# Moving the first two high/low splits of the dense expert weights from the start of the expert phase into the tail of routing, on ScalarE and VectorE

A Trainium2 kernel in raw Bass, reviewed for correctness before it was run.

## The reference

~~~python
import jax, jax.numpy as jnp
from jax import lax
import numpy as np
D_MODEL = 1024
BATCH = 1
SEQ = 128
DEPTH = 2
DEC_BATCH = 1
DEC_SEQ = 512
PAST_LEN = 128
GRID_W = 64
N_MIXERS = 2
N_ATTN_LAYERS = (DEPTH + N_MIXERS - 1) // N_MIXERS
N_POOL_LAYERS = DEPTH // N_MIXERS
N_HEADS = 8
N_KV_HEADS = 2
HEAD_DIM = 128
GROUP = N_HEADS // N_KV_HEADS
QKV_DIM = (N_HEADS + 2 * N_KV_HEADS) * HEAD_DIM
ROPE_AXIS_DIM = HEAD_DIM // 2
ROPE_THETA = 10000.0
Q_BLOCK = 128
POOL_WINDOWS = (2, 4, 8, 16)
N_POOL_GROUPS = 4
POOL_GROUP_DIM = D_MODEL // N_POOL_GROUPS
PEER_HEADS = 8
PEER_N_KEYS = 128
PEER_N_EXPERTS = PEER_N_KEYS * PEER_N_KEYS
PEER_TOPK = 16
PEER_QUERY_DIM = 256
PEER_HALF = PEER_QUERY_DIM // 2
PEER_BLOCK = 128
EPS = 1e-6
kernel_name = "hybrid_dit_gqa_pool_peer_step"
def rmsnorm(x, g):
    xf = x.astype(jnp.float32)
    y = xf * lax.rsqrt(jnp.mean(xf * xf, axis=-1, keepdims=True) + EPS)
    return y.astype(x.dtype) * g
def adaln(cond, w, b):
    m = jax.nn.silu(cond) @ w + b
    return jnp.split(m, 6, axis=-1)
def modulate(x, g, shift, scale):
    return rmsnorm(x, g) * (1.0 + scale) + shift
def grid_rope_tables(n):
    rows = n // GRID_W
    row = jnp.repeat(jnp.arange(rows), GRID_W).astype(jnp.float32)
    col = jnp.tile(jnp.arange(GRID_W), rows).astype(jnp.float32)
    half = ROPE_AXIS_DIM // 2
    inv = jnp.power(ROPE_THETA, -jnp.arange(half, dtype=jnp.float32) / half)
    ar = row[:, None] * inv[None, :]
    ac = col[:, None] * inv[None, :]
    return (jnp.cos(ar), jnp.sin(ar), jnp.cos(ac), jnp.sin(ac))
def rotate(x, cos, sin):
    half = x.shape[-1] // 2
    cos = cos[:, None, :].astype(x.dtype)
    sin = sin[:, None, :].astype(x.dtype)
    x1, x2 = x[..., :half], x[..., half:]
    return jnp.concatenate([x1 * cos - x2 * sin, x1 * sin + x2 * cos], axis=-1)
def apply_rope2d(x, tables):
    cr, sr, cc, sc = tables
    return jnp.concatenate([rotate(x[..., :ROPE_AXIS_DIM], cr, sr),
                            rotate(x[..., ROPE_AXIS_DIM:], cc, sc)], axis=-1)
def qkv_proj(h, w_qkv, q_g, k_g):
    b, s, _ = h.shape
    qkv = h @ w_qkv
    nq = N_HEADS * HEAD_DIM
    nk = N_KV_HEADS * HEAD_DIM
    q = qkv[..., :nq].reshape(b, s, N_HEADS, HEAD_DIM)
    k = qkv[..., nq:nq + nk].reshape(b, s, N_KV_HEADS, HEAD_DIM)
    v = qkv[..., nq + nk:].reshape(b, s, N_KV_HEADS, HEAD_DIM)
    return rmsnorm(q, q_g), rmsnorm(k, k_g), v
def block_attention(q, k, v):
    b, s = q.shape[:2]
    nb = s // Q_BLOCK
    qb = q.reshape(b, nb, Q_BLOCK, N_KV_HEADS, GROUP, HEAD_DIM).transpose(1, 0, 2, 3, 4, 5)
    scale = HEAD_DIM ** -0.5
    def one(qi):
        sc = jnp.einsum('bqkgd,btkd->bkgqt', qi, k).astype(jnp.float32) * scale
        p = jax.nn.softmax(sc, axis=-1).astype(v.dtype)
        return jnp.einsum('bkgqt,btkd->bqkgd', p, v)
    o = lax.map(one, qb)
    return o.transpose(1, 0, 2, 3, 4, 5).reshape(b, s, N_HEADS * HEAD_DIM)
def pool_mixer(h, w, scale):
    b, s, _ = h.shape
    hf = h.astype(jnp.float32)
    t = jnp.arange(s)
    outs = []
    for j, win in enumerate(POOL_WINDOWS):
        xg = hf[..., j * POOL_GROUP_DIM:(j + 1) * POOL_GROUP_DIM]
        cs = jnp.concatenate([jnp.zeros((b, 1, POOL_GROUP_DIM), jnp.float32), jnp.cumsum(xg, axis=1)], axis=1)
        lo = jnp.clip(t - win // 2, 0, s)
        hi = jnp.clip(t + win // 2, 0, s)
        mean = (cs[:, hi] - cs[:, lo]) / (hi - lo).astype(jnp.float32)[None, :, None]
        outs.append((mean - xg).astype(h.dtype) @ w[j])
    return jnp.concatenate(outs, axis=-1) * scale
def peer(h, wq, keys, u, v):
    b, s, d = h.shape
    x = h.reshape(-1, d)
    t = x.shape[0]
    q = (x @ wq).reshape(t, PEER_HEADS, 2, PEER_HALF)
    sc = jnp.einsum('thpc,hpnc->thpn', q, keys).astype(jnp.float32)
    s_top, i_top = lax.top_k(sc, PEER_TOPK)
    cand = (s_top[:, :, 0, :, None] + s_top[:, :, 1, None, :]).reshape(t, PEER_HEADS, PEER_TOPK * PEER_TOPK)
    cs, ci = lax.top_k(cand, PEER_TOPK)
    i1 = jnp.take_along_axis(i_top[:, :, 0], ci // PEER_TOPK, axis=-1)
    i2 = jnp.take_along_axis(i_top[:, :, 1], ci % PEER_TOPK, axis=-1)
    idx = i1 * PEER_N_KEYS + i2
    g = jax.nn.softmax(cs, axis=-1).astype(h.dtype)
    nb = t // PEER_BLOCK
    xb = x.reshape(nb, PEER_BLOCK, d)
    ib = idx.reshape(nb, PEER_BLOCK, PEER_HEADS, PEER_TOPK)
    gb = g.reshape(nb, PEER_BLOCK, PEER_HEADS, PEER_TOPK)
    def one(args):
        xi, ii, gi = args
        a = jnp.einsum('thkd,td->thk', u[ii], xi)
        act = jax.nn.gelu(a, approximate=False) * gi
        return jnp.einsum('thk,thkd->td', act, v[ii])
    out = lax.map(one, (xb, ib, gb))
    return out.reshape(b, s, d)
def setup_inputs(seed: int = 0) -> dict:
    key = jax.random.key(seed)
    ks = jax.random.split(key, 24)
    f32 = jnp.float32
    nrm = lambda k, shp: jax.random.normal(k, shp, f32)
    return {
        "x_prompt": nrm(ks[0], (BATCH, SEQ, D_MODEL)),
        "x_sample": nrm(ks[1], (DEC_BATCH, DEC_SEQ, D_MODEL)),
        "cache_k": nrm(ks[2], (DEC_BATCH, N_ATTN_LAYERS, PAST_LEN, N_KV_HEADS, HEAD_DIM)),
        "cache_v": nrm(ks[3], (DEC_BATCH, N_ATTN_LAYERS, PAST_LEN, N_KV_HEADS, HEAD_DIM)),
        "c": nrm(ks[4], (DEC_BATCH, D_MODEL)),
        "c_ctx": nrm(ks[5], (D_MODEL,)),
        "ada_w": nrm(ks[6], (DEPTH, D_MODEL, 6 * D_MODEL)) * (0.5 * D_MODEL ** -0.5),
        "ada_b": nrm(ks[7], (DEPTH, 6 * D_MODEL)) * 0.02,
        "norm_mix_g": 1.0 + 0.1 * nrm(ks[8], (DEPTH, D_MODEL)),
        "norm_ffn_g": 1.0 + 0.1 * nrm(ks[9], (DEPTH, D_MODEL)),
        "final_norm_g": 1.0 + 0.1 * nrm(ks[10], (D_MODEL,)),
        "attn_w_qkv": nrm(ks[11], (N_ATTN_LAYERS, D_MODEL, QKV_DIM)) * D_MODEL ** -0.5,
        "attn_q_norm_g": 1.0 + 0.1 * nrm(ks[12], (N_ATTN_LAYERS, HEAD_DIM)),
        "attn_k_norm_g": 1.0 + 0.1 * nrm(ks[13], (N_ATTN_LAYERS, HEAD_DIM)),
        "attn_w_o": nrm(ks[14], (N_ATTN_LAYERS, N_HEADS * HEAD_DIM, D_MODEL)) * (N_HEADS * HEAD_DIM) ** -0.5,
        "pool_w": nrm(ks[15], (N_POOL_LAYERS, N_POOL_GROUPS, POOL_GROUP_DIM, POOL_GROUP_DIM)) * POOL_GROUP_DIM ** -0.5,
        "pool_scale": 1.0 + 0.1 * nrm(ks[16], (N_POOL_LAYERS, D_MODEL)),
        "peer_wq": nrm(ks[17], (DEPTH, D_MODEL, PEER_HEADS * PEER_QUERY_DIM)) * D_MODEL ** -0.5,
        "peer_keys": nrm(ks[18], (DEPTH, PEER_HEADS, 2, PEER_N_KEYS, PEER_HALF)) * PEER_HALF ** -0.5,
        "peer_u": nrm(ks[19], (DEPTH, PEER_N_EXPERTS, D_MODEL)) * D_MODEL ** -0.5,
        "peer_v": nrm(ks[20], (DEPTH, PEER_N_EXPERTS, D_MODEL)),
    }
def reference(x_prompt, x_sample, cache_k, cache_v, c, c_ctx, ada_w, ada_b, norm_mix_g, norm_ffn_g,
              final_norm_g, attn_w_qkv, attn_q_norm_g, attn_k_norm_g, attn_w_o, pool_w, pool_scale,
              peer_wq, peer_keys, peer_u, peer_v):
    x = x_prompt
    new_k_list = []
    new_v_list = []
    for i in range(DEPTH):
        sh1, sc1, g1, sh2, sc2, g2 = adaln(c_ctx, ada_w[i], ada_b[i])
        h = modulate(x, norm_mix_g[i], sh1, sc1)
        j = i // N_MIXERS
        if i % N_MIXERS == 0:
            q, k, v = qkv_proj(h, attn_w_qkv[j], attn_q_norm_g[j], attn_k_norm_g[j])
            new_k_list.append(k)
            new_v_list.append(v)
            mix = block_attention(q, k, v) @ attn_w_o[j]
        else:
            mix = pool_mixer(h, pool_w[j], pool_scale[j])
        x = x + g1 * mix
        h = modulate(x, norm_ffn_g[i], sh2, sc2)
        x = x + g2 * peer(h, peer_wq[i], peer_keys[i], peer_u[i], peer_v[i])
    y_prompt = rmsnorm(x, final_norm_g)
    new_k = jnp.stack(new_k_list, axis=1)
    new_v = jnp.stack(new_v_list, axis=1)
    x = x_sample
    tables = grid_rope_tables(x_sample.shape[1])
    for i in range(DEPTH):
        sh1, sc1, g1, sh2, sc2, g2 = [m[:, None, :] for m in adaln(c, ada_w[i], ada_b[i])]
        h = modulate(x, norm_mix_g[i], sh1, sc1)
        j = i // N_MIXERS
        if i % N_MIXERS == 0:
            q, k, v = qkv_proj(h, attn_w_qkv[j], attn_q_norm_g[j], attn_k_norm_g[j])
            q = apply_rope2d(q, tables)
            k = apply_rope2d(k, tables)
            k_all = jnp.concatenate([cache_k[:, j], k], axis=1)
            v_all = jnp.concatenate([cache_v[:, j], v], axis=1)
            mix = block_attention(q, k_all, v_all) @ attn_w_o[j]
        else:
            mix = pool_mixer(h, pool_w[j], pool_scale[j])
        x = x + g1 * mix
        h = modulate(x, norm_ffn_g[i], sh2, sc2)
        x = x + g2 * peer(h, peer_wq[i], peer_keys[i], peer_u[i], peer_v[i])
    y_sample = rmsnorm(x, final_norm_g)
    return (y_prompt, y_sample, new_k, new_v)
_drawn_inputs = setup_inputs
def setup_inputs(seed=0):
    import zlib
    import numpy as np
    out = dict(_drawn_inputs(seed))
    spreads = {}
    factors = {'attn_q_norm_g': 2.679}
    for name, (base, spread) in spreads.items():
        noise = np.random.default_rng([zlib.crc32(name.encode()), seed]).standard_normal(out[name].shape)
        drawn = base * np.exp(spread * noise) if base else spread * noise
        out[name] = __import__('jax').numpy.asarray(drawn.astype(out[name].dtype))
    for name, factor in factors.items():
        out[name] = (out[name] * factor).astype(out[name].dtype)
    return out
~~~

## The kernel before

This version passed the check below.

Parts that the change does not touch are left out, as marked.

~~~python
from contextlib import ExitStack
import numpy as np
import concourse.bass as bass
from concourse import mybir
ALU = mybir.AluOpType
ACT = mybir.ActivationFunctionType
AX = mybir.AxisListType
F32 = mybir.dt.float32
U32 = mybir.dt.uint32
P = 128
D = 1024
K = D // P
DEPTH = 2
TS, TP = 512, 128
T = TS + TP
TILES = T // P
SEGS = ((0, TS), (TS, T))
NH, NKV, HD = 8, 2, 128
KT = (P + TS) // P
SCALE = HD ** -0.5
EPS = 1e-6
WINDOWS = (2, 4, 8, 16)
PH, NKEY, TOPK = 8, 128, 16
HP = 2 * PH
BLOCKS = ((0, 1, 16), (1, 2, 8), (3, 4, 4), (7, 9, 2))
CANDS = sum(n * w for _, n, w in BLOCKS)
NCAND = CANDS - 1
NE = NKEY * NKEY
CH = 512
NADA = 6 * D // CH
NMIX = 2 * D // CH
PAD = 8
PW = PAD + TS + 2 * PAD + TP + PAD
PSEG = ((PAD, PAD + TS), (3 * PAD + TS, 3 * PAD + T))
LOWEST = -3.0e38
GT = 2
DT = TILES - GT
TD = DT * P
NG = GT * P
RING = 8
GROUP = 8
GROUPS = NKEY // GROUP
ITERS = GROUPS // 2
ROWS = NG // ITERS
PER = ROWS // GROUP
PAIRS = NKEY // 2
TB = 64
HOT = 4
SLOTS = 4
HALF = PH // 2
UNITS = 2 * TILES
CHUNKS = 4 * TILES
SCR = 3
ADA_AT = (1, 3, 3)
F32R = mybir.dt.float32r
O_C = 0
O_B = O_C + 2 * K
O_G = O_B + DEPTH * 6 * K
O_H = O_G + 5 * K
O_PS = O_H + 2
N_SMALL = O_PS + K
C_ID, C_ONE, C_ROT, C_IO, C_SEL = 0, P, 2 * P, 3 * P, 4 * P
C_TH = C_SEL + 2
C_RT = C_TH + TOPK
N_RT = sum(w - 1 for w in WINDOWS)
N_CONST = C_RT + N_RT
CG = 4
CW = P // CG
ADA_FIRST = [(0, j) for j in range(NMIX)]
ADA_MID = [(0, j) for j in range(NMIX, 5 * D // CH)]
ADA_LATER = [(0, j) for j in range(5 * D // CH, NADA)] + [(1, j) for j in range(NADA)]
# ... lines 72 to 135 left out
def build(nc, ins, outs):
    xT_d, small_d, const_d, trig_d, ck_d, cv_d, ada_d, qkv_d, wo_d, pw_d, wq_d, keys_d, u_d, v_d, uT_d, vP_d = ins
    y_d, nk_d, nv_d = outs
    ORDER = order_of_units()
    A, Dn, Tn, Mn = {}, {}, {}, {}
    BEFORE, R, R_END = {}, {}, {}
# ... lines 142 to 155 left out
    STORES, LAST_LOAD = {}, {}
# ... lines 157 to 168 left out
    CN = {c[0]: n for n, c in enumerate(chunks)}
    with ExitStack() as ctx:
        def sb(name, shape, dt=F32, where=None):
            return (where or ctx).enter_context(nc.sbuf_tensor(name, shape, dt))
        def sem(name):
            return ctx.enter_context(nc.semaphore(name))
        bankA = [ctx.enter_context(nc.psum_tensor(f"bankA{i}", [P, 1024], F32)) for i in range(2)]
        bankD = [ctx.enter_context(nc.psum_tensor(f"bankD{i}", [P, 1024], F32)) for i in range(2)]
        gates_d = nc.dram_tensor("gates_scratch", [TD // TB, P, NKEY, TB], F32).ap()
# ... lines 178 to 180 left out
        const = sb("const", [P, N_CONST])
        epsb = sb("epsb", [P, 1])
        rstd = sb("rstd", [P, TILES])
        cs = sb("cs", [P, K, CW])
# ... lines 185 to 188 left out
        aval = sb("aval", [P, NG])
        actg = sb("actg", [P, NG])
        a8 = sb("a8", [P, ROWS])
        idxc = sb("idxc", [P, 2, RING], U32)
# ... lines 193 to 198 left out
        with ExitStack() as front:
            std = sb("std", [P, T], where=front)
            keys = sb("keys", [P, HP, NKEY], where=front)
            adar = sb("adar", [P, 2, CH], where=front)
            wch = sb("wch", [P, 2, K * CH], where=front)
# ... lines 204 to 220 left out
            QT, OT = qT[:, 0:NH, :], qT[:, NH:2 * NH, :]
            PT = sq[:, :, :].rearrange("p k t -> p (k t)").rearrange("p (b j q) -> p b j q", b=2, j=KT)
            with ExitStack() as rt:
                gbuf = sb("gbuf", [P, 2, NKEY, TB], where=rt)
                hot = sb("hot", [P, SLOTS, 2, HOT, P], where=rt)
                mask = sb("mask", [P, 2, HALF, TOPK, TOPK], where=rt)
                sc = sb("sc", [P, SCR, 4, NKEY], where=rt)
                sc2 = sb("sc2", [P, 8, NKEY], where=rt)
                cand = sb("cand", [P, HALF, CANDS], where=rt)
                cand2 = sb("cand2", [P, HALF, CANDS], where=rt)
# ... lines 231 to 247 left out
            with ExitStack() as dn:
                uraw = sb("uraw", [P, 2, 2 * D], where=dn)
                vraw = sb("vraw", [P, 2, 2 * D], where=dn)
                hh = sb("hh", [P, K, TD], F32R, where=dn)
                hl = sb("hl", [P, K, TD], F32R, where=dn)
                htok = sb("htok", [P, GT, D], where=dn)
                uh = sb("uh", [P, 2, D], F32R, where=dn)
                ul = sb("ul", [P, 2, D], F32R, where=dn)
                vh = sb("vh", [P, 2, D], F32R, where=dn)
                vl = sb("vl", [P, 2, D], F32R, where=dn)
# ... lines 258 to 272 left out
        iotap = bankD[0][:, 512:512 + P]
        ytok = uraw[:, :, :].rearrange("p s d -> p (s d)")[:, 0:DT * D].rearrange("p (t d) -> p t d", d=D)
        abank = [bankA[0][:, 512 * i:512 * i + TD] for i in range(2)]
        ybank = [bankA[1], bankD[0], bankD[1]]
# ... lines 277 to 326 left out
        h_split = sem("h_split")
        uraw_ready = [sem(f"uraw_ready{i}") for i in range(2)]
        vraw_ready = [sem(f"vraw_ready{i}") for i in range(2)]
        gp_ready = [sem(f"gp_ready{i}") for i in range(2)]
        uh_ready = sem("uh_ready")
        ul_ready = sem("ul_ready")
        vh_ready = sem("vh_ready")
        vl_ready = sem("vl_ready")
        a_done = sem("a_done")
        gelu_ready = sem("gelu_ready")
        wm_ready = sem("wm_ready")
# ... lines 338 to 344 left out
        dense_begun = sem("dense_begun")
        act_passed = sem("act_passed")
        idx_ready = sem("idx_ready")
        idx_copied = sem("idx_copied")
# ... lines 349 to 358 left out
        def _(sp):
# ... lines 360 to 374 left out
            def load_u(L, p, slot):
                sp.dma_start(uraw[:, slot, :], uT_d[L, bass.ds(p, 1)].rearrange("o p n -> (o p) n")
                             ).then_inc(uraw_ready[slot], 16)
            def load_v(L, p, slot):
                sp.dma_start(vraw[:, slot, :], vP_d[L, bass.ds(p, 1)].rearrange("o p n -> (o p) n")
# ... lines 380 to 384 left out
            def expert_loads(L):
                def group(g, last=False):
                    for p in range(GROUP // 2):
                        q = g * GROUP + (2 * p + L * NKEY)
                        if not (last and p >= 2):
                            sp.wait_ge(ul_ready, q + (2 + 2))
                            load_u(L, g * (GROUP // 2) + (p + 2), p % 2)
                            sp.wait_ge(vl_ready, q + (2 + 2))
# ... lines 393 to 408 left out
            for i in range(2):
                sp.sem_inc(stored[i], 16)
            sp.dma_start(small[:, :], small_d).then_inc(small_ready, 16)
            for n, (name, last) in enumerate(chunks):
# ... lines 413 to 439 left out
                if n in LAST_LOAD:
                    L = LAST_LOAD[n]
# ... lines 442 to 450 left out
        def _(pool):
            pool.sem_inc(hotg_ready, 1)
            for L in range(DEPTH):
                if L == 1:
# ... lines 455 to 480 left out
                def scale_hot(t):
                    pool.wait_ge(pickT_ready, t + 1 + L * DT)
                    with pool.Fori(0, P // HOT // SLOTS) as k:
                        for b in range(SLOTS):
                            pool.wait_ge(hot_ready, (t + L * DT) * (P // HOT) + k * SLOTS + (b + 1))
                            pool.sem_inc(pool_passed, 1)
                            t0 = k * SLOTS * HOT + b * HOT
                            pool.tensor_tensor(
# ... lines 489 to 496 left out
                def gather_ring(table, i, it, g):
# ... lines 498 to 501 left out
                    pool.wait_ge(idx_copied, it * (ROWS // RING) + (g + 1))
                    pool.sem_inc(pool_passed, 1)
                    for j in range(RING):
                        pool.wait_ge(rows_free, it * ROWS + (g * RING + j + 1))
                        pool.sem_inc(pool_passed, 1)
                        gather(table, j, g)
                for s in range(UNITS - 1):
                    pick_keys(s)
                    if s in (2, 4, 6):
                        scale_hot(s // 2 - 1)
                pool.wait_ge(split_h, L + 1)
                pool.tensor_tensor(hl[:, :, :], hT[:, :, 0:TD], hh[:, :, :].bitcast(F32), ALU.subtract
                                   ).then_inc(h_split, 1)
                pool.wait_ge(h_split, L + 1)
                pool.wait_ge(htok_full, (L + 1) * GT)
                pool.wait_ge(r_full, R_END[L])
                pool.wait_ge(idx_ready, (L + 1) * GT)
                with pool.Fori(0, ITERS) as i:
                    for g in range(ROWS // RING):
                        gather_ring(u_d, i, i + L * 2 * ITERS, g)
                with pool.Fori(0, ITERS) as i:
                    for g in range(ROWS // RING):
                        gather_ring(v_d, i, i + (L * 2 + 1) * ITERS, g)
        @block.scalar
        def _(act):
            act.wait_ge(small_ready, 16)
            act.wait_ge(cs_zeroed, 1)
            act.activation(cs[:, :, 0:2], small[:, O_C:O_C + 2 * K].rearrange("p (k c) -> p k c", c=2),
                           ACT.Silu).then_inc(cond_ready, 1)
            def turn_and_score(u):
                L = u // CHUNKS
                act.wait_ge(qT_full, u + 1)
                act.copy(qTt[:, :], turned[L]).then_inc(qT_copied, 1)
                if u >= SCR:
                    act.wait_ge(sc_used, u - SCR + 1)
                act.wait_ge(sc_full, u + 1)
                act.copy(sc[:, u % SCR, :, :], scored[L].rearrange("p (c n) -> p c n", n=NKEY)).then_inc(sc_copied, 1)
            def exponent(L, t):
                act.wait_ge(gexp_in, L * TILES + t + 1)
                act.activation(gt[:, t % 2, :], gt[:, t % 2, :], ACT.Exp).then_inc(gexp_out, 1)
            def keep_gates(L, t):
                for half in range(2):
                    n0 = ((L * DT + t) * 2 + half) * (TB // HOT)
                    act.wait_ge(stored[half], 16 * (L * DT + t + 1))
                    with act.Fori(0, TB // HOT // 2) as k:
                        for b in range(2):
                            act.wait_ge(g_full, k * 2 + (n0 + b + 1 + SLOTS))
                            act.copy(gbuf[:, half, :, bass.ds(k * 2 * HOT + b * HOT, HOT)],
                                     bankD[1][:, b * 512:(b + 1) * 512].rearrange("p (t i) -> p i t", i=NKEY)
                                     ).then_inc(g_out, 1)
            def route(L):
                waiting = None
                for name in route_order(L):
                    kind = name[0]
                    if kind == "wq":
                        if waiting is not None:
                            turn_and_score(waiting)
                            if waiting == L * CHUNKS + 6:
                                exponent(L, 0)
                        n = R[name]
                        act.wait_ge(r_full, n + 1)
                        act.copy(qtok[:, :], ring[L][n % 2]).then_inc(r_free, 1)
                        waiting = (L * TILES + name[2]) * 4 + name[3]
                        continue
                    if kind == "ada":
                        n = R[name]
                        act.wait_ge(r_full, n + 1)
                        act.copy(adar[:, name[2] % 2, :], ring[L][n % 2]).then_inc(r_free, 1)
                    elif kind == "adat":
                        n = R[name]
                        act.wait_ge(r_full, n + 1)
                        j = name[2]
                        act.copy(mod[:, name[1], j // 2, 4 * (j % 2):4 * (j % 2) + 4, :],
                                 ring[L][n % 2][:, 0:8].rearrange("p (m c) -> p m c", c=2)).then_inc(r_free, 1)
                    if waiting is not None:
                        turn_and_score(waiting)
                        waiting = None
                    if kind == "gates":
                        exponent(L, name[2] + 1)
                        keep_gates(L, name[2])
                    elif kind == "htok":
                        act.wait_ge(stored[1], 16 * ((L + 1) * DT + 1))
                        act.copy(hh[:, :, :], hT[:, :, 0:TD]).then_inc(split_h, 1)
                        for j in range(GT):
                            act.wait_ge(htok_full, L * GT + j + 1)
                            act.copy(htok[:, j, :], htok_bank[L][j][:, :]).then_inc(htok_ready, 1)
                exponent(L, TILES - 1)
            def experts(L):
                def split_u(q, b, c, n):
                    act.wait_ge(a_done, q + 1)
                    act.sem_inc(act_passed, 1)
                    act.wait_ge(uraw_ready[b], n * 16 + 16)
                    act.copy(uh[:, c, :], uraw[:, b, c * D:(c + 1) * D]).then_inc(uh_ready, 1)
                def group(g, last=False):
                    for c in range(GROUP):
                        q = g * GROUP + (c + L * NKEY)
                        n = g * (GROUP // 4) + (c // 4 + L * (PAIRS // 2))
                        b = c // 2 % 2
                        act.wait_ge(wl_ready, q + 1)
                        act.sem_inc(act_passed, 1)
                        act.wait_ge(a_done, q + 3)
                        act.activation(wt[:, c % 2, :], abank[c % 2], ACT.Gelu).then_inc(gelu_ready, 1)
                        act.wait_ge(v_done, q + 1)
                        act.sem_inc(act_passed, 1)
                        act.wait_ge(vraw_ready[b], n * 16 + 16)
                        act.copy(vh[:, c % 2, :], vraw[:, b, c % 2 * D:(c % 2 + 1) * D]).then_inc(vh_ready, 1)
                        act.wait_ge(wm_ready, q + 5)
                        act.copy(wh[:, c % 2, :], wt[:, c % 2, :]).then_inc(wh_ready, 1)
                        if not (last and c >= GROUP - 2):
                            split_u(q + 2, 1 - b, c % 2, n + b)
                act.activation(actg[:, 0:1], epsb[:, 0:1], ACT.Gelu)
                for c in range(2):
                    split_u(L * NKEY + c, 0, c, L * (PAIRS // 2))
                act.wait_ge(dense_begun, L + 1)
                with act.Fori(0, ITERS) as g:
                    group(g)
                act.wait_ge(u_done, L + 1)
                act.activation(actg[:, :], aval[:, :], ACT.Gelu).then_inc(gelu_done, 1)
                with act.Fori(ITERS, GROUPS - 1) as g:
                    group(g)
                group(GROUPS - 1, last=True)
                act.wait_ge(v_done, (L + 1) * NKEY + 2)
                act.copy(ytok[:, 0, :], ybank[0][:, :]).then_inc(yt_act, 1)
                act.copy(ytok[:, 2, :], ybank[2][:, :]).then_inc(yt_act, 1)
            def shift(i):
                L, half = divmod(i, 2)
                for k in range(K):
                    act.wait_ge(scaled, i * K + k + 1)
                    dst = [pads[:, k, q0:q1] if i == 2 else hT[:, k, a:b] for (a, b), (q0, q1) in zip(SEGS, PSEG)]
                    for c, (a, b) in enumerate(SEGS):
                        last = act.activation(dst[c], hT[:, k, a:b], ACT.Identity,
                                              bias=mod[:, L, 3 * half, k, c:c + 1])
                    last.then_inc(h_ready, 1)
                act.sem_inc(a_free, 1)
            act.sem_inc(gelu_ready, 2)
            act.sem_inc(g_out, 2)
            for name, cls in ORDER:
                kind = name[0]
                if kind == "experts":
                    route(name[1])
                    experts(name[1])
# ... lines 643 to 646 left out
                if kind == "norm":
                    i = name[1]
                    if i == 0:
                        act.wait_ge(in_ready, 32)
                        act.wait_ge(step, 1)
                    act.activation(actg[:, 0:1], epsb[:, 0:1], ACT.Sqrt)
                    for k in range(K):
                        if i in (1, 3):
# ... lines 655 to 658 left out
                    act.wait_ge(a_full, n + 1)
                    act.copy(std[:, :], bank[:, 0:T]).then_inc(a_free, 1)
                    continue
                if kind == "nrow":
# ... lines 663 to 673 left out
                if kind == "ada":
                    act.copy(adar[:, name[2] % 2, :], bank[:, 0:CH]).then_inc(free, 1)
                elif kind == "adat":
                    L, j = name[1:]
                    act.copy(mod[:, L, j // 2, 4 * (j % 2):4 * (j % 2) + 4, :],
                             bank[:, 0:8].rearrange("p (m c) -> p m c", c=2)).then_inc(free, 1)
                elif kind == "proj":
                    b = name[1] % 2
                    act.activation(hsq[:, b, :], bank[:, 0:T], ACT.Square).then_inc(hsq_ready, 1)
                    act.copy(qraw[:, b, :], bank[:, 0:T]).then_inc(a_free, 1)
                elif kind == "hsum":
                    act.activation(hstd[:, name[1] % 2, :], bank[:, 0:T], ACT.Sqrt, bias=epsb[:, 0:1],
                                   scale=1.0 / HD).then_inc(a_free, 1)
                elif kind == "ntok":
                    act.activation(rstd[:, :], bank[:, 0:TILES], ACT.Sqrt, bias=epsb[:, 0:1],
                                   scale=1.0 / (CW * D)).then_inc(a_free, 1)
                elif kind == "v":
                    dst = vA[:, 1 + name[1], :] if name[1] < TILES - 1 else vP[:, :]
                    act.copy(dst, bank[:, 0:NKV * HD]).then_inc(a_free, 1)
                elif kind == "score":
                    b = name[1] % 2
                    w = KT * P if name[1] % TILES < TILES - 1 else P
                    act.activation(prob[:, b, 0:w], bank[:, 0:w], ACT.Exp, bias=smx[:, b, 1:2],
                                   scale=SCALE, accum_out=smx[:, b, 2:3]).then_inc(a_free, 1)
                elif kind == "pv":
                    act.copy(OT[:, name[1], :], bank[:, 0:T]).then_inc(m_free, 1)
        @block.vector
        def _(v):
# ... lines 702 to 812 left out
            def pooling():
                v.wait_ge(pads_zeroed, 1)
                edge = C_RT
                for j, win in enumerate(WINDOWS):
                    half = win // 2
                    v.wait_ge(h_ready, 2 * K + 2 * j + 2)
                    if j:
                        v.wait_ge(pooled_ready, j)
                    centre = pads[:, 2 * j:2 * j + 2, :]
                    s, w, d, cur = 1, PW, 0, centre
                    while s < win:
                        w -= s
                        then(v.tensor_tensor(win2[:, d, :, 0:w], cur[:, :, 0:w], cur[:, :, s:s + w], ALU.add))
                        s, d, cur = 2 * s, 1 - d, win2[:, d, :, :]
                    for a, b in PSEG:
                        sides = [(a - half, half, edge)]
                        if half > 1:
                            sides.append((b - win + 1, half - 1, edge + half))
                        for p0, n, c in sides:
                            last = v.tensor_tensor(cur[:, :, p0:p0 + n], cur[:, :, p0:p0 + n],
                                                   const[:, c:c + n].unsqueeze(1).to_broadcast([P, 2, n]), ALU.mult)
                    then(last)
                    edge += win - 1
                    for c, (a, b) in enumerate(SEGS):
                        q0, q1 = PSEG[c]
                        last = v.scalar_tensor_tensor(out=sq[:, 2 * j:2 * j + 2, a:b], in0=cur[:, :, q0 - half:q1 - half],
                                                      scalar=1.0 / win, in1=centre[:, :, q0:q1],
                                                      op0=ALU.mult, op1=ALU.subtract)
                    last.then_inc(pooled_ready, 1)
                    if j:
                        for m in (2 * j - 2, 2 * j - 1):
                            update(("pool", m), m, (1, 2))
                for m in (K - 2, K - 1):
                    update(("pool", m), m, (1, 2))
            def routing(L):
                by_tile = lambda x: x[:, :].rearrange("p (s t) -> p t s", t=GT)
                heads = lambda x: x.rearrange("p (h k) -> p h k", k=TOPK)
                def search(t, hf):
                    u0 = (L * TILES + t) * 4 + 2 * hf
                    s = L * UNITS + 2 * t + hf
                    for some in ((0,), (1,)) if t == 0 and hf == 0 else ((0, 1),):
                        sets = [(j, i, i % 2, 2 * j + i // 2) for j in some for i in range(4)]
                        for j in some:
                            v.wait_ge(sc_copied, u0 + j + 1)
                            for i in range(4):
                                last = v.max(top[:, i % 2, 2 * j + i // 2, 0:8], sc[:, (u0 + j) % SCR, i, :])
                        then(last)
                        for j, i, c, h in sets:
                            v.max_index(topi[:, c, h, 0:8], top[:, c, h, 0:8], sc[:, (u0 + j) % SCR, i, :])
                        for j, i, c, h in sets:
                            last = v.match_replace(out=sc2[:, 4 * j + i, :], in_to_replace=top[:, c, h, 0:8],
                                                   in_values=sc[:, (u0 + j) % SCR, i, :], imm_value=LOWEST)
                            if i == 3:
                                last.then_inc(sc_used, 1)
                        v.wait_ge(sc_used, u0 + some[-1] + 1)
                        for j, i, c, h in sets:
                            last = v.max(top[:, c, h, 8:16], sc2[:, 4 * j + i, :])
                        then(last)
                        for j, i, c, h in sets:
                            last = v.max_index(topi[:, c, h, 8:16], top[:, c, h, 8:16], sc2[:, 4 * j + i, :])
                    o = 0
                    for i0, ni, w in BLOCKS:
                        last = v.tensor_tensor(cand[:, :, o:o + ni * w].rearrange("p t (a b) -> p t a b", b=w),
# ... lines 876 to 882 left out
                    v.tensor_copy(topf[:, 0, :, 0:1], topi[:, 0, :, 0:1])
                    v.tensor_tensor(topf[:, 0, :, 1:TOPK], topi[:, 0, :, 1:TOPK], topi[:, 0, :, 0:TOPK - 1], ALU.subtract)
                    for h in range(HALF):
                        last = v.max(csv[:, h, 0:8], cand[:, h, 0:NCAND])
# ... lines 887 to 903 left out
                    last = v.tensor_tensor(heads(gt[:, t % 2, hf * n:(hf + 1) * n]), csv[:, :, :],
                                           csv[:, :, 0:1].to_broadcast([P, HALF, TOPK]), ALU.subtract)
                    if hf:
                        last.then_inc(gexp_in, 1)
# ... lines 908 to 928 left out
                def row_numbers(t):
                    i1, i2 = i12[:, t % 2, 0, :], i12[:, t % 2, 1, :]
                    v.wait_ge(mask_done, L * UNITS + 2 * t + 2)
                    then(v.tensor_scalar(i1, i1, float(L * NKEY), None, ALU.add))
                    v.scalar_tensor_tensor(out=by_tile(idx)[:, t - DT, :], in0=i1, scalar=float(NKEY), in1=i2,
                                           op0=ALU.mult, op1=ALU.add).then_inc(idx_ready, 1)
                def one_hots(t):
# ... lines 936 to 938 left out
                                  ).then_inc(pickT_ready, 1)
                    v.wait_ge(pickT_ready, t + 1 + L * DT)
                    with v.Fori(0, P // HOT // SLOTS) as k:
                        for b in range(SLOTS):
                            n = (t + L * DT) * (P // HOT) + k * SLOTS + b
                            t0 = k * SLOTS * HOT + b * HOT
                            v.wait_ge(g_full, n + 1)
                            v.sem_inc(dve_passed, 1)
                            v.tensor_tensor(
                                hot[:, b, :, :, :],
                                pickT[:, 0:2, bass.ds(t0, HOT)].unsqueeze(3).to_broadcast([P, 2, HOT, P]),
                                iotap.unsqueeze(1).unsqueeze(1).to_broadcast([P, 2, HOT, P]), ALU.is_equal
                            ).then_inc(hot_ready, 1)
                    v.wait_ge(hot_ready, (t + 1 + L * DT) * (P // HOT))
                if L == 0:
                    v.wait_ge(out_done, 32)
                v.memset(low4[:, :], TOPK - 1)
                then(v.tensor_copy(iotap, iota))
                for t in range(TILES):
                    search(t, 0)
                    if t:
                        normalise(t - 1)
                    if t == TILES - 1:
                        row_numbers(t - 1)
                    search(t, 1)
                    if 1 <= t <= DT:
                        one_hots(t - 1)
                for c in range(2):
                    last = v.tensor_tensor(mask[:, c, :, :, :], mask[:, c, :, :, :],
                                           topf[:, c, :, :].unsqueeze(2).to_broadcast([P, HALF, TOPK, TOPK]), ALU.mult)
                last.then_inc(mask_scaled, 1)
                v.wait_ge(mask_scaled, (L + 1) * UNITS)
                t = TILES - 1
                for c in range(2):
                    last = v.tensor_reduce(heads(i12[:, t % 2, c, HALF * TOPK:PH * TOPK]), mask[:, c, :, :, :], AX.X, ALU.add)
                last.then_inc(mask_done, 1)
                row_numbers(t)
                normalise(t)
                v.wait_ge(idx_ready, (L + 1) * GT)
                v.wait_ge(routed, (L + 1) * TILES)
            def experts(L):
                def split_u(q, b, c):
                    v.wait_ge(uh_ready, q + 1)
                    v.tensor_tensor(ul[:, c, :], uraw[:, b, c * D:(c + 1) * D], uh[:, c, :].bitcast(F32), ALU.subtract
                                    ).then_inc(ul_ready, 1)
                def u_row(g, r):
                    n = (g + L * 2 * ITERS) * (ROWS // RING) + r // RING
                    v.wait_ge(row_ready[r % RING], n * 16 + 16)
                    v.tensor_tensor_reduce(out=row_buf[r % RING], in0=row_buf[r % RING], in1=htok[:, r % GT, :],
                                           scale=1.0, scalar=0.0, op0=ALU.mult, op1=ALU.add,
                                           accum_out=a8[:, r:r + 1]).then_inc(rows_free, 1)
                def v_row(g, r):
                    it = g - ITERS + (L * 2 + 1) * ITERS
                    v.wait_ge(row_ready[r % RING], (it * (ROWS // RING) + r // RING) * 16 + 16)
                    v.wait_ge(rows_free, it * ROWS + (RING + r - 1))
                    v.scalar_tensor_tensor(out=acc[:, r % GT, :], in0=row_buf[r % RING], scalar=a8[:, r:r + 1],
                                           in1=acc[:, r % GT, :], op0=ALU.mult, op1=ALU.add).then_inc(rows_free, 1)
                def group(g, row, last=False):
                    for c in range(GROUP):
                        q = g * GROUP + (c + L * NKEY)
                        b = c // 2 % 2
                        v.wait_ge(gelu_ready, q + 3)
                        v.wait_ge(gp_ready[c // 4], (g + L * GROUPS) * 16 + 16)
                        w3 = wt[:, c % 2, :].rearrange("p (b t) -> p b t", t=TB)
                        v.tensor_tensor(w3, w3, gp[c // 4][:, :, c % 4, :], ALU.mult).then_inc(wm_ready, 1)
                        v.wait_ge(vh_ready, q + 1)
                        v.tensor_tensor(vl[:, c % 2, :], vraw[:, b, c % 2 * D:(c % 2 + 1) * D],
                                        vh[:, c % 2, :].bitcast(F32), ALU.subtract).then_inc(vl_ready, 1)
                        v.wait_ge(wh_ready, q + 1)
                        v.tensor_tensor(wl[:, c % 2, :], wt[:, c % 2, :], wh[:, c % 2, :].bitcast(F32), ALU.subtract
                                        ).then_inc(wl_ready, 1)
                        row(g, c * PER)
                        row(g, c * PER + 1)
                        if not (last and c >= GROUP - 2):
                            split_u(q + 2, 1 - b, c % 2)
                        row(g, c * PER + 2)
                        row(g, c * PER + 3)
                v.wait_ge(g_out, (L + 1) * DT * (P // HOT) + 2)
                v.sem_inc(dense_begun, 1)
                for c in range(2):
                    split_u(L * NKEY + c, 0, c)
                v.wait_ge(htok_ready, (L + 1) * GT)
                with v.Fori(0, ITERS) as g:
                    group(g, u_row)
                    v.wait_ge(rows_free, g * ROWS + (L * 2 * ITERS * ROWS + ROWS + RING))
                    v.tensor_copy(aval[:, bass.ds(g * ROWS, ROWS)], a8[:, :]).then_inc(step, 1)
                    v.wait_ge(step, g + (steps[0] + 1))
                    v.sem_inc(dve_passed, 1)
                steps[0] += ITERS
                v.sem_inc(u_done, 1)
                v.wait_ge(r_full, R_END[L])
                then(v.memset(acc[:, :, :], 0.0))
                v.wait_ge(gelu_done, L + 1)
                then(v.tensor_tensor(actg[:, :], actg[:, :], gate[:, :], ALU.mult))
                def v_group(g, last=False):
                    it = g - ITERS + (L * 2 + 1) * ITERS
                    v.wait_ge(rows_free, it * ROWS + RING)
                    i0 = (g - ITERS) * ROWS
                    v.tensor_copy(a8[:, :], actg[:, i0:i0 + ROWS] if last else actg[:, bass.ds(i0, ROWS)]
                                  ).then_inc(step, 1)
                    v.wait_ge(step, g - ITERS + (steps[0] + 1))
                    v.sem_inc(dve_passed, 1)
                    group(g, v_row, last)
                with v.Fori(ITERS, GROUPS - 1) as g:
                    v_group(g)
                v_group(GROUPS - 1, last=True)
                steps[0] += ITERS
                if L == 0:
                    modulation(0, 5, 6, ())
                    modulation(1, 0, 6, (0, 1))
                v.wait_ge(v_done, (L + 1) * NKEY + 2)
                v.tensor_copy(ytok[:, 1, :], ybank[1][:, :]).then_inc(yt_dve, 1)
                v.wait_ge(rows_free, RING + (L + 1) * 2 * NG)
                for m in range(K):
                    update(("ob", L, m), m, (L, 5))
            v.memset(cs[:, :, :], 0.0).then_inc(cs_zeroed, 1)
            then(v.memset(epsb[:, :], EPS))
            v.sem_inc(rows_free, RING)
            v.sem_inc(ul_ready, 2)
            v.sem_inc(vl_ready, 2)
            v.sem_inc(wl_ready, 2)
            v.sem_inc(wm_ready, 4)
            v.wait_ge(small_ready, 16)
            v.wait_ge(in_ready, 32)
# ... lines 1063 to 1074 left out
        def _(pe):
# ... lines 1076 to 1079 left out
            def turn(u):
                L = u // CHUNKS
# ... lines 1082 to 1087 left out
            def score(u):
                L = u // CHUNKS
# ... lines 1090 to 1167 left out
            def experts(L):
                def scan(q, c):
                    pe.wait_ge(gelu_ready, q + 1)
                    pe.wait_ge(ul_ready, q + 3)
                    for k in range(K):
                        hi, lo = uh[:, c, k * P:(k + 1) * P], ul[:, c, k * P:(k + 1) * P]
                        pe.matmul(abank[c], hi, hh[:, k, :], start=k == 0, stop=False)
                        pe.matmul(abank[c], hi, hl[:, k, :], start=False, stop=False)
                        last = pe.matmul(abank[c], lo, hh[:, k, :], start=False, stop=k == K - 1)
                    last.then_inc(a_done, 1)
                def spread(q, c, first, final):
                    pe.wait_ge(vl_ready, q + 3)
# ... lines 1180 to 1188 left out
                def group(g, first=False, last=False):
                    for c in range(GROUP):
                        q = g * GROUP + (c + L * NKEY)
                        if not (last and c == GROUP - 1):
                            scan(q + 1, (c + 1) % 2)
# ... lines 1194 to 1198 left out
                pe.wait_ge(htok_ready, (L + 1) * GT)
                scan(L * NKEY, 0)
                group(0, first=True)
                with pe.Fori(1, GROUPS - 1) as g:
                    group(g)
                group(GROUPS - 1, last=True)
            pe.sem_inc(g_full, SLOTS)
            pe.sem_inc(a_done, 2)
            pe.sem_inc(v_done, 2)
            for name, cls in ORDER:
                kind = name[0]
# ... lines 1210 to 1359 left out
def kernel(x_prompt, x_sample, cache_k, cache_v, c, c_ctx, ada_w, ada_b, norm_mix_g, norm_ffn_g,
# ... lines 1361 to 1382 left out
    wq = np.stack([rows(w, CH) for w in arr["peer_wq"]])
    keys = np.ascontiguousarray(arr["peer_keys"].reshape(DEPTH, HP, NKEY, P).transpose(0, 3, 1, 2))
    uT = np.ascontiguousarray(arr["peer_u"].reshape(DEPTH, PAIRS, 2, P, K, P).transpose(0, 1, 5, 2, 4, 3)
                              ).reshape(DEPTH, PAIRS, P, 2 * D)
    vP = np.ascontiguousarray(arr["peer_v"].reshape(DEPTH, PAIRS, 2, P, D).transpose(0, 1, 3, 2, 4)
                              ).reshape(DEPTH, PAIRS, P, 2 * D)
    ins = dict(xT=xT, small=small, const=const, trig=trig, ck=ck, cv=cv, ada=ada, qkv=qkv, wo=wo, pw=pw,
               wq=wq, keys=keys, u=arr["peer_u"], v=arr["peer_v"], uT=uT, vP=vP)
    outs = dict(yT=(P, K, T), nk=(P, NKV, P), nv=(P, NKV * HD))
    nc = _bacc.Bacc("TRN2", target_bir_lowering=False, num_devices=1)
    in_aps = [nc.dram_tensor("in_" + n, a.shape, F32, kind="ExternalInput").ap() for n, a in ins.items()]
    out_aps = [nc.dram_tensor("out_" + n, s, F32, kind="ExternalOutput").ap() for n, s in outs.items()]
# ... lines 1395 to 1401 left out
~~~

## The change

Before the dense expert loop can start, the first pair of expert weight rows must be split into a rounded high part `uh` and a remainder `ul`. The change does this at the end of routing: ScalarE makes `uh` after the `htok` copies and before the last tile's exponent, and VectorE makes `ul` before it finishes the last mask and softmax. TensorE can then start its first scans while VectorE is still closing the routing. A one-column Exp is issued before the split, as a table warm-up.

~~~diff
--- before.py
+++ after.py
@@ -527,8 +527,13 @@
             act.wait_ge(small_ready, 16)
             act.wait_ge(cs_zeroed, 1)
             act.activation(cs[:, :, 0:2], small[:, O_C:O_C + 2 * K].rearrange("p (k c) -> p k c", c=2),
                            ACT.Silu).then_inc(cond_ready, 1)
+            def split_u(q, b, c, n):
+                act.wait_ge(a_done, q + 1)
+                act.sem_inc(act_passed, 1)
+                act.wait_ge(uraw_ready[b], n * 16 + 16)
+                act.copy(uh[:, c, :], uraw[:, b, c * D:(c + 1) * D]).then_inc(uh_ready, 1)
             def turn_and_score(u):
                 L = u // CHUNKS
                 act.wait_ge(qT_full, u + 1)
                 act.copy(qTt[:, :], turned[L]).then_inc(qT_copied, 1)
@@ -584,15 +589,13 @@
                         act.copy(hh[:, :, :], hT[:, :, 0:TD]).then_inc(split_h, 1)
                         for j in range(GT):
                             act.wait_ge(htok_full, L * GT + j + 1)
                             act.copy(htok[:, j, :], htok_bank[L][j][:, :]).then_inc(htok_ready, 1)
+                act.activation(actg[:, 0:1], epsb[:, 0:1], ACT.Exp)
+                for c in range(2):
+                    split_u(L * NKEY + c, 0, c, L * (PAIRS // 2))
                 exponent(L, TILES - 1)
             def experts(L):
-                def split_u(q, b, c, n):
-                    act.wait_ge(a_done, q + 1)
-                    act.sem_inc(act_passed, 1)
-                    act.wait_ge(uraw_ready[b], n * 16 + 16)
-                    act.copy(uh[:, c, :], uraw[:, b, c * D:(c + 1) * D]).then_inc(uh_ready, 1)
                 def group(g, last=False):
                     for c in range(GROUP):
                         q = g * GROUP + (c + L * NKEY)
                         n = g * (GROUP // 4) + (c // 4 + L * (PAIRS // 2))
@@ -609,10 +612,8 @@
                         act.copy(wh[:, c % 2, :], wt[:, c % 2, :]).then_inc(wh_ready, 1)
                         if not (last and c >= GROUP - 2):
                             split_u(q + 2, 1 - b, c % 2, n + b)
                 act.activation(actg[:, 0:1], epsb[:, 0:1], ACT.Gelu)
-                for c in range(2):
-                    split_u(L * NKEY + c, 0, c, L * (PAIRS // 2))
                 act.wait_ge(dense_begun, L + 1)
                 with act.Fori(0, ITERS) as g:
                     group(g)
                 act.wait_ge(u_done, L + 1)
@@ -843,8 +844,12 @@
                         for m in (2 * j - 2, 2 * j - 1):
                             update(("pool", m), m, (1, 2))
                 for m in (K - 2, K - 1):
                     update(("pool", m), m, (1, 2))
+            def split_u(q, b, c):
+                v.wait_ge(uh_ready, q + 1)
+                v.tensor_tensor(ul[:, c, :], uraw[:, b, c * D:(c + 1) * D], uh[:, c, :].bitcast(F32), ALU.subtract
+                                ).then_inc(ul_ready, 1)
             def routing(L):
                 by_tile = lambda x: x[:, :].rearrange("p (s t) -> p t s", t=GT)
                 heads = lambda x: x.rearrange("p (h k) -> p h k", k=TOPK)
                 def search(t, hf):
@@ -963,8 +968,10 @@
                     search(t, 1)
                     if 1 <= t <= DT:
                         one_hots(t - 1)
                 for c in range(2):
+                    split_u(L * NKEY + c, 0, c)
+                for c in range(2):
                     last = v.tensor_tensor(mask[:, c, :, :, :], mask[:, c, :, :, :],
                                            topf[:, c, :, :].unsqueeze(2).to_broadcast([P, HALF, TOPK, TOPK]), ALU.mult)
                 last.then_inc(mask_scaled, 1)
                 v.wait_ge(mask_scaled, (L + 1) * UNITS)
@@ -976,12 +983,8 @@
                 normalise(t)
                 v.wait_ge(idx_ready, (L + 1) * GT)
                 v.wait_ge(routed, (L + 1) * TILES)
             def experts(L):
-                def split_u(q, b, c):
-                    v.wait_ge(uh_ready, q + 1)
-                    v.tensor_tensor(ul[:, c, :], uraw[:, b, c * D:(c + 1) * D], uh[:, c, :].bitcast(F32), ALU.subtract
-                                    ).then_inc(ul_ready, 1)
                 def u_row(g, r):
                     n = (g + L * 2 * ITERS) * (ROWS // RING) + r // RING
                     v.wait_ge(row_ready[r % RING], n * 16 + 16)
                     v.tensor_tensor_reduce(out=row_buf[r % RING], in0=row_buf[r % RING], in1=htok[:, r % GT, :],
@@ -1014,10 +1017,8 @@
                         row(g, c * PER + 2)
                         row(g, c * PER + 3)
                 v.wait_ge(g_out, (L + 1) * DT * (P // HOT) + 2)
                 v.sem_inc(dense_begun, 1)
-                for c in range(2):
-                    split_u(L * NKEY + c, 0, c)
                 v.wait_ge(htok_ready, (L + 1) * GT)
                 with v.Fori(0, ITERS) as g:
                     group(g, u_row)
                     v.wait_ge(rows_free, g * ROWS + (L * 2 * ITERS * ROWS + ROWS + RING))
~~~

## The check

The check is the build for the chip, then a run in the instruction-level simulator with its race detector on. The run must end, and the outputs must be finite and agree with the reference within bounds. The ways it can end:

A. it passes
B. a data race: two accesses to the same memory (SBUF, PSUM or DRAM) that nothing orders, a PSUM bank conflict among them
C. a semaphore race: a wait that different increments can meet, or an increment or clear that is not ordered with a wait and can change what the wait sees
D. deadlock or hang: instructions wait on each other for ever, whether the build finds the cycle, the simulator stops, or the run times out
E. NaN or inf turns up in an output or on the way
F. wrong values: finite, but they differ from the reference by more than the check allows
G. a read of memory that was never written or still holds another tile's data, or an access out of bounds
H. the build refuses the kernel: no space, an operand or instruction that the hardware rules do not allow, or a check of the builder such as low-precision accumulation
I. the chip stops the program with an error

## The review, before the run

**Aliasing.** This is the first risk, because the `dn` tensors reuse the `rt` bytes. Per partition, `gbuf` takes 0–65536, `hot` 65536–81920, `mask` 81920–90112, then `sc`. On the other side `uraw` and `vraw` take 0–32768 (exactly `gbuf` half 0). `hh`, `hl` and `htok` take 32768–65536 (half 1), `uh` 65536–73728 and `ul` 73728–81920. So `uh` and `ul` cover `hot` and nothing else. `mask`, `sc`, `cand` and the top-k tiles, some of which VectorE still uses after the moved split, lie under `vh`, `vl` and later tensors. Those are written only after `act.wait_ge(dense_begun, L + 1)` or from VectorE's own later code.

**`hot` before `uh`.** TensorE is the last reader of `hot`. The final `keep_gates` waits `k * 2 + (n0 + b + 1 + SLOTS)`. For L=0, t=2, half=1 this is 14+80+1+1+4 = 100, which is 4 initial plus all 96 increments. For L=1 it is 196 = 4+192. ScalarE therefore writes `uh` after every read of `hot`.

**`hot` before `ul`.** VectorE now writes `ul` before its `g_out` wait. It first waits `uh_ready >= q + 1`, which ScalarE raises after those `g_full` waits, so the order holds transitively. The Pool scaling of `hot` precedes the TensorE reads.

**Counts.**
- `a_done` starts at 2. L=0 needs 1 and 2; L=1 needs 129 and 130, and layer 0 ends at 130.
- `uraw_ready[0]` needs 16 for L=0. For L=1 it needs 33·16, after 32 loads of slot 0 in layer 0.
- `ul_ready` reaches 4 after two splits. `scan` needs 3 and 4, and SP's first reload needs 4. That reload follows both engines' reads of slot 0.
- Each layer still makes the same number of splits.

**Earlier TensorE start.** `scan` no longer implies that routing has ended.
- It writes `abank` in `bankA[0]`. ScalarE's copies of the ring, turn, score and `htok` banks all precede `uh_ready`, and `htok_ready` is waited for as well.
- VectorE's visible tail works in SBUF, and its `iotap` reads ended with `one_hots`.
- `spread` still needs `vl_ready`, which comes after `dense_begun`.
- `hl` comes from Pool. The old `ul_ready` did not order it either, so the unchanged, omitted TensorE lines must wait on `h_split`.

**Deadlock.** VectorE now waits for ScalarE before the last mask product and `normalise(4)`. Before the split, ScalarE needs only earlier VectorE work: `sc_used`, `gexp_in` up to tile 3, and `hot`. `exponent(L, 4)` needs `gexp_in` from `search(4, 1)`, which precedes the VectorE split.

The open point is SP's first `load_u`, in lines not shown. If it waited on `dense_begun` or `routed`, the old order would survive and the new one would hang. The layout argues against that: `uraw` and `vraw` fit `gbuf` half 0, so a wait on `stored[0]` is enough. The old ScalarE code also waited for `uraw_ready` before `dense_begun`.

**Exp warm-up.** It writes `actg[:, 0:1]`, and the Gelu warm-up soon writes the same column on the same engine, with no wait between them that covers the first write. ScalarE is strict FIFO and nobody reads the value, so the result is harmless. The author puts waits on some same-engine reuse, such as `pooled_ready` before `win2`. If the detector counts same-engine write-after-write, this would be flagged. VectorE's layer 0 reads of `actg` are ordered before it through `wm_ready`.

**Scope, shapes, numerics.** Both `split_u` helpers are defined before use in their engine functions. Operands, dtypes and arithmetic are unchanged, and exp(1e-6) is finite.

**Least trust:** the hidden SP wait before the first `load_u`, then the two `actg` warm-up writes.

A 70%, B 14%, C 2%, D 9%, E 1%, F 1%, G 1%, H 1%, I 1%

Forecast: A

## The result

The version failed with a data race.

~~~text
RaceCondition: Single-core race (core 0)
WRITE(actg) without proper synchronization with prior op WRITE(actg) which is Activation instruction #350, but this WRITE is only synchronized with Activation instructions through #347.
Prior Instruction I-2913 : ACT Activation out=[dt.float32@actg_set:[[256, 128], [1, 1]]] in=[dt.float32@epsb_set:[[1, 128], [1, 1]], 0, 1, 0] func=ActivationFunctionType.Exp 
Current Instruction I-2924 : ACT Activation out=[dt.float32@actg_set:[[256, 128], [1, 1]]] in=[dt.float32@epsb_set:[[1, 128], [1, 1]], 0, 1, 0] func=ActivationFunctionType.Gelu 
~~~

## The repair

A later version passed the same check. Against the failing version:

~~~diff
--- before.py
+++ after.py
@@ -584,19 +584,19 @@
                     if kind == "gates":
                         exponent(L, name[2] + 1)
                         keep_gates(L, name[2])
                     elif kind == "htok":
                         act.wait_ge(stored[1], 16 * ((L + 1) * DT + 1))
                         act.copy(hh[:, :, :], hT[:, :, 0:TD]).then_inc(split_h, 1)
                         for j in range(GT):
                             act.wait_ge(htok_full, L * GT + j + 1)
                             act.copy(htok[:, j, :], htok_bank[L][j][:, :]).then_inc(htok_ready, 1)
-                act.activation(actg[:, 0:1], epsb[:, 0:1], ACT.Exp)
+                act.activation(actg[:, 1:2], epsb[:, 0:1], ACT.Exp)
                 for c in range(2):
                     split_u(L * NKEY + c, 0, c, L * (PAIRS // 2))
                 exponent(L, TILES - 1)
             def experts(L):
                 def group(g, last=False):
                     for c in range(GROUP):
                         q = g * GROUP + (c + L * NKEY)
                         n = g * (GROUP // 4) + (c // 4 + L * (PAIRS // 2))
                         b = c // 2 % 2
~~~

## Why

The fault is a pair of ScalarE table warm-ups that write the same column of `actg`. The change added `act.activation(actg[:, 0:1], epsb[:, 0:1], ACT.Exp)` at the tail of `route(L)`. `experts(L)` already opened with `act.activation(actg[:, 0:1], epsb[:, 0:1], ACT.Gelu)`. Before the change, no other write of that column stood so close to the Gelu.

The instruction numbers in the message fit this pair with nothing missing, taking one number per statement. The Exp is I-2913. Each `split_u` call issues a wait on `a_done`, a `sem_inc`, a wait on `uraw_ready` and a copy. Two calls make eight instructions, I-2914 to I-2921. `exponent(L, TILES - 1)` adds a wait and an Exp on `gt`, I-2922 and I-2923. The Gelu is I-2924, which is the number printed.

The Exp carries no `then_inc` of its own, and no drain stands between the two writes, so here its completion can be learnt only through a later increment that returns to ScalarE. None of the three kinds of wait between the two writes brings one back:

- `act.wait_ge(a_done, q + 1)` asks for 1 and 2 in layer 0, and `pe.sem_inc(a_done, 2)` meets both at the start. In layer 1 it asks for counts already reached in layer 0.
- `act.wait_ge(uraw_ready[b], n * 16 + 16)` is met by a load that must be finished before the first `uh` copy. It therefore cannot depend on that copy.
- `act.wait_ge(gexp_in, L * TILES + t + 1)` for the last tile is met inside `search(4, 1)`. VectorE runs that before its own moved `split_u`, so before it has waited for `uh_ready`.

Apart from `act.sem_inc(act_passed, 1)`, which no copy or activation carries, `uh_ready` is the first signal ScalarE raises after the Exp. VectorE consumes it after it has already given the `gexp_in` that ScalarE waits for. The Gelu is therefore known to follow ScalarE work only up to #347, while the Exp is #350. That is the message.

The repair changes one line: the Exp warm-up now writes `actg[:, 1:2]`. The two warm-ups share no byte, so they need no order. This is a cure and not a way round the check, because the conflicting access is gone. Both columns are next written by the full-width `act.activation(actg[:, :], aval[:, :], ACT.Gelu)`. That instruction waits for `u_done`, which VectorE raises after a whole dense loop of waits on ScalarE signals such as `uh_ready` and `gelu_ready`.

The moved splits, the early writes of `uh` and `ul` over `hot`, and the earlier TensorE start are unchanged in the repaired version, and it passed. They have no part in this failure.

The evidence does not settle which wait gave the knowledge up to #347. Counted back from #350, with only copies and activations numbered, #347 would be the copy into `hh`, provided `htok` comes last in `route_order(L)`, which is not printed. The message does not name the layer either.

## On a chip

Nothing in the printed code suggests harm on a chip: both writes are table warm-ups whose value is not read in the lines printed, and the full-width Gelu overwrites the column before `actg` is used, so either landing order gives the same result. The Trainium skill's PSUM page also gives ScalarE's queue as strict FIFO; no chip run is shown, and here the checker alone objects.

## The review in hindsight

The review found the exact pair and then forecast A. It wrote that the Gelu warm-up "soon writes the same column on the same engine, with no wait between them that covers the first write", which is the message in substance.

The step that went wrong is "ScalarE is strict FIFO and nobody reads the value, so the result is harmless". That answers whether the numbers suffer, while the check asks whether two accesses to one memory are ordered. It left "If the detector counts same-engine write-after-write, this would be flagged" as an unresolved condition and gave B 14%.

The code leaned towards the stricter reading. The review itself cited the wait on `pooled_ready`, a VectorE wait on VectorE's own signal before it reuses `win2`. The kernel also wraps chained VectorE writes in `then(...)`, whose definition is not printed, and `v_group` waits on `step` right after its own copy raises it. A kernel that passed the check while paying for such waits is evidence that queue order alone does not count as order between two VectorE instructions.

The aliasing, count and deadlock arguments led to sound conclusions, and the repaired version, which keeps all of that code, passed.

## What to carry to other kernels

When a change adds a throw-away instruction, such as a table warm-up, treat its output as a real write. List the other writers and readers of those bytes, and look for a semaphore path from the completion of the earlier access to the later one, even when both sit in one engine's queue. The race detector in this run did not accept queue order for two ScalarE writes, and a dead value did not excuse them. Giving two dummy ScalarE writes different bytes removes the need to order them with each other; each must still be ordered with every other access of its bytes, such as the full-width Gelu here and the same warm-up in the next layer.
